# A change to a kernel

A Trainium2 kernel in Tile. Each change is traced through the code before it is run; then its result is given, and at the end why.

## The inputs

From the reference program:

~~~python
D_MODEL = 1024
BATCH = 1
SEQ = 512
DEPTH = 1
DEC_BATCH = 1
DEC_SEQ = 2048
PAST_LEN = 128
HEAD_DIM = 64
DIFF_HEADS = D_MODEL // (4 * HEAD_DIM)
DIFF_VDIM = 2 * HEAD_DIM
DIFF_WIDTH = DIFF_HEADS * DIFF_VDIM
SWA_HEADS = D_MODEL // (2 * HEAD_DIM)
SWA_KV_HEADS = SWA_HEADS // 4
SWA_GROUP = SWA_HEADS // SWA_KV_HEADS
SWA_WIDTH = SWA_HEADS * HEAD_DIM
MIX_WIDTH = DIFF_WIDTH + SWA_WIDTH
WINDOW = 128
BLOCK = 128
QBLOCK = 128
N_EXPERTS = 16
EXPERT_FF = 1024
CAPACITY_FACTOR = 2
ROPE_THETA = 10000.0
EPS = 1e-6
W_DQ = DIFF_HEADS * 2 * HEAD_DIM
W_DK = DIFF_HEADS * 2 * HEAD_DIM
W_DV = DIFF_WIDTH
W_SQ = SWA_HEADS * HEAD_DIM
W_SK = SWA_KV_HEADS * HEAD_DIM
W_SV = SWA_KV_HEADS * HEAD_DIM
IN_WIDTH = W_DQ + W_DK + W_DV + W_SQ + W_SK + W_SV
kernel_name = "hymba_diff_band_gqa_expert_choice_encoder"
_drawn_inputs = setup_inputs
def setup_inputs(seed: int = 0) -> dict:
    key = jax.random.key(seed)
    ks = jax.random.split(key, 24)
    f32 = jnp.float32
    nrm = lambda k, shape, s: jax.random.normal(k, shape, f32) * s
    gain = lambda k, shape: 1.0 + 0.05 * jax.random.normal(k, shape, f32)
    return {
        "x_prompt": nrm(ks[0], (BATCH, SEQ, D_MODEL), 1.0),
        "x_sample": nrm(ks[1], (DEC_BATCH, DEC_SEQ, D_MODEL), 1.0),
        "attn_norm": gain(ks[2], (DEPTH, D_MODEL)),
        "w_in": nrm(ks[3], (DEPTH, D_MODEL, IN_WIDTH), D_MODEL ** -0.5),
        "diff_q_norm": gain(ks[4], (DEPTH, HEAD_DIM)),
        "diff_k_norm": gain(ks[5], (DEPTH, HEAD_DIM)),
        "lambda_q1": nrm(ks[6], (DEPTH, HEAD_DIM), 0.1),
        "lambda_k1": nrm(ks[7], (DEPTH, HEAD_DIM), 0.1),
        "lambda_q2": nrm(ks[8], (DEPTH, HEAD_DIM), 0.1),
        "lambda_k2": nrm(ks[9], (DEPTH, HEAD_DIM), 0.1),
        "diff_subln": gain(ks[10], (DEPTH, DIFF_VDIM)),
        "swa_q_norm": gain(ks[11], (DEPTH, HEAD_DIM)),
        "swa_k_norm": gain(ks[12], (DEPTH, HEAD_DIM)),
        "swa_sink": nrm(ks[13], (DEPTH, SWA_HEADS), 0.5),
        "w_out": nrm(ks[14], (DEPTH, MIX_WIDTH, D_MODEL), MIX_WIDTH ** -0.5),
        "ffn_norm": gain(ks[15], (DEPTH, D_MODEL)),
        "w_router": nrm(ks[16], (DEPTH, D_MODEL, N_EXPERTS), D_MODEL ** -0.5),
        "w_gate": nrm(ks[17], (DEPTH, N_EXPERTS, D_MODEL, EXPERT_FF), D_MODEL ** -0.5),
        "w_up": nrm(ks[18], (DEPTH, N_EXPERTS, D_MODEL, EXPERT_FF), D_MODEL ** -0.5),
        "w_down": nrm(ks[19], (DEPTH, N_EXPERTS, EXPERT_FF, D_MODEL), EXPERT_FF ** -0.5),
    }
def setup_inputs(seed=0):
    import zlib
    import numpy as np
    out = dict(_drawn_inputs(seed))
    spreads = {}
    factors = {'lambda_q1': 87.24,
     'lambda_k2': 100.924,
     'swa_q_norm': 6.672,
     'swa_k_norm': 8.0,
     'swa_sink': 8.0,
     'lambda_k1': 3.313}
    for name, (base, spread) in spreads.items():
        noise = np.random.default_rng([zlib.crc32(name.encode()), seed]).standard_normal(out[name].shape)
        drawn = base * np.exp(spread * noise) if base else spread * noise
        out[name] = __import__('jax').numpy.asarray(drawn.astype(out[name].dtype))
    for name, factor in factors.items():
        out[name] = (out[name] * factor).astype(out[name].dtype)
    return out
~~~

## The kernel

This version passes the check below. Parts that the changes do not touch are left out, as marked.

~~~python
import math
from contextlib import ExitStack
import concourse.bass as bass
import concourse.tile as tile
from concourse import mybir
from concourse.masks import make_identity
F32 = mybir.dt.float32
F32R = mybir.dt.float32r
BF = mybir.dt.bfloat16
I32 = mybir.dt.int32
AF = mybir.ActivationFunctionType
OP = mybir.AluOpType
AX = mybir.AxisListType.X
PSUM = bass.MemoryType.PSUM
DRAM = bass.MemoryType.DRAM
P = 128
D = 1024
KD = D // P
HD = 64
NS, NP = 16, 4
NB = NS + NP
T = NB * P
HEADS = 4
E = 16
CS, CP = 256, 64
# ... lines 26 to 31 left out
class Plan:
# ... lines 33 to 39 left out
    def op(s, turn, engine, length, f, *args, r=(), w=(), ring=None):
        i = len(s.ops)
        deps = {s.last[k] for k in [*r, *w] if k in s.last}
        for k in w:
            deps |= s.readers.pop(k, set())
            s.last[k] = i
        for name, n, key in s.listed(ring):
            keys = s.rings.setdefault(name, [])
            if keys:
                deps |= set(keys[-1][1][:1])
            if len(keys) >= n:
                deps |= set(keys[-n][1])
            keys.append((key, []))
        for k in r:
            s.readers.setdefault(k, set()).add(i)
        for keys in s.rings.values():
            for key, users in keys:
                if key in r or key in w:
                    users.append(i)
        s.ops.append((engine, length, f, args, deps - {i}, turn))
        return i
    def run(s):
        n = len(s.ops)
        after = [[] for _ in range(n)]
# ... lines 64 to 68 left out
        for i in range(n):
            if not left[i]:
                wait.setdefault(s.ops[i][0], []).append(i)
        order = []
        for _ in range(n):
# ... lines 74 to 84 left out
            for j in after[i]:
# ... lines 86 to 88 left out
                if not left[j]:
                    wait.setdefault(s.ops[j][0], []).append(j)
        for t, i in sorted(order):
            s.ops[i][2](*s.ops[i][3])
def hybrid_encoder_kernel(tc, a, out_s, out_p):
    nc = tc.nc
    ctx = ExitStack()
    def pool(stack, name, bufs=1, space=None, side=None):
        if space is DRAM:
            return stack.enter_context(tc.tile_pool(name=name, bufs=bufs, space=space))
        kw = {} if space is None else {"space": space}
        if side is not None:
            kw["side"] = side
        return stack.enter_context(tc.tile_pool(name=name, bufs=bufs, reuse_waits="tile", **kw))
    with ctx:
# ... lines 104 to 107 left out
        q_d = dram.tile([HEADS, 2, P, T], F32, name="q_d")
        k_d = dram.tile([HEADS, 2, P, T], F32, name="k_d")
        v_d = dram.tile([T, 512], F32, name="v_d")
        do_d = dram.tile([T, 512], F32, name="do_d")
        so_d = dram.tile([512, T], F32, name="so_d")
# ... lines 113 to 117 left out
        ident = cst.tile([P, P], F32, name="ident")
# ... lines 119 to 133 left out
        def split_w(hi, lo, raw, gain=None):
            if gain is None:
                nc.scalar.activation(hi, raw, AF.Copy)
                nc.vector.tensor_sub(lo, raw, hi.bitcast(F32))
            else:
                nc.scalar.activation(hi, raw, AF.Copy, scale=gain)
                nc.vector.scalar_tensor_tensor(lo, raw, gain, hi.bitcast(F32), op0=OP.mult, op1=OP.subtract)
        def mm3(out, xh, xl, wh, wl, start, stop):
            nc.tensor.matmul(out, xh, wh, start=start, stop=False)
            nc.tensor.matmul(out, xh, wl, start=False, stop=False)
            nc.tensor.matmul(out, xl, wh, start=False, stop=stop)
        def posblk(b):
            return b if b < NS else b - NS
        with ExitStack() as st:
# ... lines 148 to 164 left out
                return [(p or xsp).tile([P, KD, P], F32R, name=f"x{c}", bufs=1 if p else 2) for c in "hl"]
# ... lines 166 to 181 left out
                raw = wr.tile([P, 4, 512], F32, name="wraw")
# ... lines 183 to 190 left out
                    t = xtp.tile([P, NS, HD], F32, name="cs", tag="xtok")
# ... lines 192 to 244 left out
                hl = wk.tile([P, HEADS, 2, P], F32R, name="hl")
# ... lines 246 to 248 left out
            def store_pairs(dst, q, b):
                pk = ps1.tile([P, HEADS, P], F32, name="pk", tag="pk")
                hl = split_pairs(pk, q, HEADS)
                nc.sync.dma_start(dst[:, :, :, b * P:(b + 1) * P].rearrange("h s p t -> p (h s) t"),
                                  hl.rearrange("p h s t -> p (h s) t").bitcast(F32))
            def zt(tag="z"):
                return ps.tile([P, 512], F32, name=tag, tag=tag)
# ... lines 256 to 293 left out
            cs = load_cs()
            raws.append(load_w(a["w_in"][1], 1, True))
            xt = load_xtok(0)
# ... lines 297 to 314 left out
            xt = load_xtok(1)
# ... lines 316 to 320 left out
            for k in range(KD):
                for b in range(2):
                    mm_k(Z[b, 1], X[b], W[1], k)
                if k == 2:
                    store_pairs(q_d, R[0, 0][0], 0)
                    stats(1, xt)
                    xt = load_xtok(2)
                    norm_now(1, 0)
                    rope_now(2, 0)
                if k == 5:
                    store_pairs(q_d, R[1, 0][0], 1)
                    stats(2, xt)
                    xt = load_xtok(3)
# ... lines 334 to 349 left out
            xt = load_xtok(4)
# ... lines 351 to 375 left out
            RING = 4
            SQ, SV, SM, RK, RQ, M8, PS, PT, PO, BO = ({} for _ in range(10))
            for b in range(3, NB):
# ... lines 379 to 410 left out
                if b + 2 < NB:
                    xt = load_xtok(b + 2)
# ... lines 413 to 418 left out
                if b == NB - 2:
                    cs = load_cs()
# ... lines 421 to 431 left out
            def values(b, z):
# ... lines 433 to 449 left out
            def store_k(b):
                t1, f, G = RK[b]
                kd = smp.tile([P, 2, 2, HD], F32, name="kd", bufs=2)
# ... lines 453 to 455 left out
            def store_k2(b):
# ... lines 457 to 460 left out
                tok = slice(sl * P, (sl + 1) * P)
# ... lines 462 to 484 left out
            def window(b):
                first, last = (0, NS - 1) if b < NS else (NS, NB - 1)
                lo_b, hi_b = max(b - 1, first), min(b + 1, last)
                return lo_b, hi_b - lo_b + 1
            def band_s(b, h):
                lo_b, nk = window(b)
                keys = slice(lo_b % RING * P, (lo_b % RING + nk) * P)
# ... lines 492 to 538 left out
                    PT[b, c] = ptp.tile([P, 2, 3, 2, P], F32R, name="pt")
                nc.scalar.activation(PT[b, c][:, 0, :nk, i], PS[b, h][:, :nk], AF.Copy)
            def band_l(b, h):
                nk = window(b)[1]
                c, i = divmod(h, 2)
                pt = PT[b, c]
                nc.vector.tensor_sub(pt[:, 1, :nk, i], PS.pop((b, h))[:, :nk], pt[:, 0, :nk, i].bitcast(F32))
            def band_v(b, c):
                lo_b, nk = window(b)
                g = c // 2
                pt = PT.pop((b, c))
                if c % 2 == 0:
                    PO[b, g] = ps1.tile([P, 2, 2, P], F32, name="po", tag="po")
# ... lines 552 to 557 left out
            def band_o(b, g, i):
                po = PO[b, g].rearrange("p c i t -> p (c i) t")
# ... lines 560 to 588 left out
            events = []
            clock = [0]
            def at(dt, f, *args):
                events.append((clock[0] + dt, len(events), f, args))
            def tick(dt):
                clock[0] += dt
                while True:
                    due = [e for e in events if e[2] is not None and e[0] <= clock[0]]
                    if not due:
                        return
                    e = min(due, key=lambda e: e[:2])
                    events[e[1]] = (e[0], e[1], None, None)
                    e[2](*e[3])
# ... lines 602 to 619 left out
            def band_ops(b, h):
                c, g, odd = h // 2, h // 4, h % 2
                s, m, t, pt, po, o = (b, h, "s"), (b, h, "m"), (b, h, "t"), (b, c, "pt"), (b, g, "po"), (b, g, "o")
# ... lines 623 to 642 left out
            def band(b):
                for h in range(8):
                    for dt, _, _, _, _, _, f, *args in band_ops(b, h):
                        at(5 * h + dt, f, b, *args)
            def drain():
                left = {(f, args) for _, _, f, args in events if f is not None}
                ops = [(40 * b + 5 * h + op[0], b, h, op) for b in range(NB - 3, NB) for h in range(8) for op in band_ops(b, h)]
                pl = Plan()
                for i, (e, d) in enumerate((("pe", 0.45), ("act", 1.0), ("dve", 1.1))):
                    pl.op(0, e, d, store_qi, NB - 1, i, w=[("q", NB - 1)])
                for _, b, h, (_, e, d, r, w, ring, f, *args) in sorted(ops, key=lambda op: op[0]):
                    if b > NB - 3 or (f, (b, *args)) in left:
                        pl.op(8 * b + h, e, d, f, b, *args, r=[*r, (b, "m8")], w=w, ring=ring)
# ... lines 656 to 661 stand in the diff
                next_x(1, i)
            part_k(0)
            xr[2] = load_xr(2)
            for b in range(1, NB):
                if b + 2 < NB:
                    xr[b + 2] = load_xr(b + 2)
                if b + 1 < NB:
                    for i in range(4):
                        at(4 + 8 * i, next_x, b + 1, i)
                if b >= 2:
                    band(b - 2)
                part_k(b)
                part_q(b)
# ... lines 675 to 690 stand in the diff
                        nc.sync.dma_start(t[r * HD:(r + 1) * HD, c].bitcast(F32), src[:, c])
            def load_keys(h):
                k = (kp1 if h % 2 else kp0).tile([P, 2, 2, NS * P], F32R, name="kd")
                load_k(k, k_d[h, :, :, :NS * P].rearrange("s (c d) t -> d c s t", d=HD))
                keys[h] = k
            def load_values(h):
                v = vp.tile([P, NS, P], F32, name="vd")
                nc.sync.dma_start(v, v_d[:NS * P, h * P:(h + 1) * P].rearrange("(b p) d -> p b d", p=P))
                values[h] = v
            def load_queries(h, i):
                q = queries[h, i] = qp.tile([P, 2, 4 * P], F32R, name="qd")
# ... lines 702 to 715 stand in the diff
                def __init__(u, n, h, i):
                    u.n, u.h, u.i, u.nb = n, h, i, NP if u.small else NS
                    u.S = {}
                def keys(u, c, hl, k0):
                    return keys[u.h][:, c, hl, k0:k0 + 512]
# ... lines 721 to 727 stand in the diff
                    c, half = divmod(j, 2)
                    s = u.S[j] = pss.tile([P, 1024], F32, name="s")
                    for jj in range(2):
                        u.qk(s[:, jj * 512:(jj + 1) * 512], c, half * 1024 + jj * 512)
                def m(u, j):
                    if j == 0:
                        u.mx = wk.tile([P, 2, 3], F32, name="cmx")
                    m = u.mx[:, j // 2]
                    nc.vector.tensor_reduce(m[:, j % 2:j % 2 + 1], u.S[j], axis=AX, op=OP.max)
                    if j % 2:
                        nc.vector.tensor_scalar(m[:, 2:], m[:, 0:1], m[:, 1:2], -SCALE, op0=OP.max, op1=OP.mult)
                def exp(u, j):
                    c, half = divmod(j, 2)
                    if j == 0:
# ... lines 742 to 748 stand in the diff
                    u.r = wk.tile([P, 2], F32, name="cr")
                    nc.vector.tensor_add(u.r, u.sm[:, :, 0], u.sm[:, :, 1])
                    u.ratio()
                def ratio(u):
# ... lines 753 to 755 left out
                def combine_v(u):
                    p0, p1 = (u.pr[c][:, :VW] for c in range(2))
                    nc.vector.scalar_tensor_tensor(p0, p1, u.r[:, 1:2], p0, op0=OP.mult, op1=OP.add)
                def combine_p(u, i):
                    p0, p1 = (u.pr[c] if u.small else u.pr[c][:, VW:] for c in range(2))
                    if i == 0:
                        nc.gpsimd.tensor_scalar(p1, p1, u.r[:, 1:2], 1.0, op0=OP.mult, op1=OP.mult)
                    else:
                        nc.gpsimd.tensor_tensor(p0, p0, p1, op=OP.add)
                def t(u, g):
                    u.pt = ps1.tile([P, 4, P], F32, name="cpt")
                    for j in range(4):
                        kb = 4 * g + j
# ... lines 769 to 779 stand in the diff
                def fin(u, i):
                    if i == 0:
                        u.o = wk.tile([P, P], F32, name="co")
                        nc.vector.tensor_scalar(u.o, u.po, u.rs[:, 0:1], None, op0=OP.mult)
                    elif i == 1:
                        u.ss = wk.tile([P, 3], F32, name="css")
                        nc.scalar.activation(wk.tile([P, P], F32, name="csq", bufs=2), u.o, AF.Square,
                                             accum_out=u.ss[:, 0:1])
                    elif i == 2:
# ... lines 789 to 793 left out
                def store(u, late):
                    b = u.i + (NS if u.small else 0)
                    (nc.gpsimd if late else nc.sync).dma_start(do_d[b * P:(b + 1) * P, u.h * P:(u.h + 1) * P], u.o)
                def plan(u, pl):
                    k, q = ("k", u.h), ("q", u.h, u.i // 4)
                    op = lambda kind, *a, **kw: pl.op(u.n + TURN[kind], *a, **kw)
                    s, m, p, r = ([(u, x, j) for j in range(4)] for x in "smpr")
                    for c in range(2):
                        for j in range(2 * c, 2 * c + 2):
                            op(f"q{j}", "pe", 0.87, u.q, j, r=[k, q], w=[s[j]], ring=("s", 3, s[j]))
# ... lines 804 to 810 stand in the diff
                    op("c", "pool", 2.9, u.combine_p, 1, r=[p[2], p[3]], w=[p[1]])
                    u.plan_out(op, ("v", u.h), p)
                def plan_out(u, op, v, p):
                    t, a, o, f = (u, "t"), (u, "a"), (u, "o"), (u, "f")
                    for g in range(u.nb // 4):
                        op(f"t{g}", "pe", 0.44, u.t, g, r=p[:1] if g == 0 else p[:2], w=[t], ring=("t", 1, t))
                        op(f"a{g}", "act", 0.5, u.tc, g, r=[t], w=[(a, g)], ring=None if g else ("a", 2, (a, g)))
                        op(f"o{g}", "pe", 0.87, u.pv, g, r=[(a, g), (a, 0), v], w=[o], ring=None if g else ("o", 1, o))
# ... lines 819 to 829 stand in the diff
                    u.mx = wk.tile([P, 2], F32, name="pmx")
# ... lines 831 to 891 stand in the diff
        slots = keep.tile([P, NS, E], F32, name="slots")
# ... lines 893 to 909 stand in the diff
            cmp = wk.tile([P, size], F32, name="cmp" + nm, tag="cmp" + nm, bufs=1).bitcast(BF)
            cmp = cmp[:, :nj * nb * E].rearrange("p (j b e) -> p j b e", j=nj, b=nb)
            t = wk.tile([P, nj, E], F32, name="t" + nm, bufs=1)
            r = wk.tile([P, E], I32, name="r" + nm, bufs=1)
            base = wk.tile([P, nj, E], I32, name="base" + nm, bufs=1)
            nc.vector.memset(th, 0)
            cf = cand.bitcast(F32)
            def over(x):
                return x[:, None, :].to_broadcast([P, nj, E])
            for i in range(30 // bits):
# ... lines 920 to 925 left out
                nc.vector.tensor_tensor(cmp, aff[:, None].to_broadcast([P, nj, nb, E]),
                                        cf[:, :, None, :].to_broadcast([P, nj, nb, E]), op=OP.is_ge)
                if i:
                    nc.vector.tensor_tensor(th, th, r, op=OP.bitwise_or)
                if bit:
# ... lines 931 to 938 stand in the diff
                with nc.allow_low_precision(reason="sums of at most seven equal powers of two are exact"):
                    nc.vector.tensor_reduce(r, t.rearrange("p j e -> p e j"), axis=AX, op=OP.add)
            nc.vector.tensor_tensor(th, th, r, op=OP.bitwise_or)
            thb = th.bitcast(F32)[:, None, :].to_broadcast([P, nb, E])
            m = wk.tile([P, 2, nb, E], BF, name="gteq" + nm, bufs=1)
            nc.vector.tensor_tensor(m[:, 0], aff, thb, op=OP.is_gt)
            nc.vector.tensor_tensor(m[:, 1], aff, thb, op=OP.is_equal)
            yield
            n = 2 * nb * E
# ... lines 948 to 954 stand in the diff
            nc.scalar.activation(run[0], sums(ones), AF.Copy)
            st, cur = 1, 0
            while st < nb:
                x, y = run[cur], run[1 - cur]
                eng.tensor_tensor(y[:, :, st:], x[:, :, st:], x[:, :, :nb - st], op=OP.add)
                eng.tensor_copy(y[:, :, :st], x[:, :, :st])
                st, cur = 2 * st, 1 - cur
            if nb == NS:
                for _ in range(3):
# ... lines 964 to 988 left out
        def w_load():
            i = state["load"]
            if i < len(chunks):
                raw = wrw.tile([P, 2048], F32, name="wraw")
                nc.sync.dma_start(raw, chunks[i])
                state["raw"][i] = raw
                state["load"] += 1
        def w_split():
            i = state["split"]
            if i < len(chunks):
                hi = wsp.tile([P, 2048], F32R, name="whi")
                lo = wsp.tile([P, 2048], F32R, name="wlo")
# ... lines 1001 to 1034 stand in the diff
            def slow(b):
# ... lines 1036 to 1042 stand in the diff
                lo = wk.tile([P, KD, P], F32R, name="ntl", bufs=1)
                split_w(hi, lo, pt)
# ... lines 1045 to 1059 stand in the diff
                out, n2d, r, aff = where(b)
                h = H[b]
                nc.sync.dma_start(out[r * P:(r + 1) * P, :], h)
                s = wk.tile([P, 3], F32, name="dst")
                n2 = wk.tile([P, D], F32, name="n2", bufs=1)
                nc.scalar.activation(n2, h, AF.Square, accum_out=s[:, 0:1])
                nc.vector.tensor_scalar(s[:, 1:2], s[:, 0:1], 1.0 / D, EPS, op0=OP.mult, op1=OP.add)
                pow_mhalf(s[:, 2:3], s[:, 1:2], 1)
                if slow(b):
                    nc.scalar.activation(n2, h, AF.Copy, scale=s[:, 2:3])
# ... lines 1070 to 1072 left out
                if b == NB - 1:
                    slot()
                nc.sync.dma_start(n2d[r * P:(r + 1) * P, :], n2)
# ... lines 1076 to 1082 stand in the diff
                                         start=(j == 0 and k == 0), stop=(j == 1 and k == KD - 1))
                lt = wk.tile([2 * E, P], F32, name="lt", bufs=1)
                nc.scalar.activation(lt, pr[:2 * E, :P], AF.Copy)
                RT[b] = pr, lt
            def router_2(b):
                out, n2d, r, aff = where(b)
                pr, lt = RT.pop(b)
                nc.tensor.transpose(pr[:, P:P + 2 * E], lt, ident[:2 * E, :2 * E])
                lg = wk.tile([P, E], F32, name="lg")
                sm = wk.tile([P, 4], F32, name="dsm")
                nc.vector.tensor_copy(lg, pr[:, P + E:P + 2 * E])
                nc.vector.tensor_add(lg, lg, pr[:, P:P + E])
                nc.vector.tensor_reduce(sm[:, 0:1], lg, axis=AX, op=OP.max)
                nc.vector.tensor_scalar(sm[:, 1:2], sm[:, 0:1], -1.0, None, op0=OP.mult)
# ... lines 1097 to 1124 stand in the diff
                if gens:
                    try:
# ... lines 1127 to 1158 stand in the diff
                    w_load()
                    w_load()
                if b == NB - 1:
                    w_split()
                    w_split()
                    w_load()
# ... lines 1165 to 1170 stand in the diff
            ps = pool(st, "psE", 2, PSUM)
            NT = NTOK
            groups = [(0, P), (P, P), (2 * P, CP)]
            class Exp:
                pass
            def onehot_s(x, b0=0, b1=NS):
                if b0 == 0:
                    x.oh = wk.tile([P, NS, CS], BF, name="oh", bufs=1)
                for b in range(b0, b1):
                    nc.vector.tensor_scalar(x.oh[:, b, :], iota_s, slots[:, b, x.e:x.e + 1], None, op0=OP.is_equal)
            def onehot_p(x):
                x.ohp = wk.tile([P, NP, 2 * CP], BF, name="ohp", bufs=1)
                for b in range(NP):
                    nc.vector.tensor_scalar(x.ohp[:, b, :], iota_p, slotp[:, b, x.e:x.e + 1], None, op0=OP.is_equal)
            def pick(x, g0, g1):
                e = x.e
                if g0 == 0:
# ... lines 1188 to 1194 stand in the diff
                    for b in range(nb):
                        lhs = x.oh[:, b, gi * P:(gi + 1) * P] if gi < 2 else x.ohp[:, b, :]
                        rhs = (auxs if gi < 2 else auxp)[:, b, e, :]
                        nc.tensor.matmul(pav[:, gi, :5], lhs, rhs, start=(b == 0), stop=(b == nb - 1))
                gs = slice(g0, g1)
# ... lines 1200 to 1212 left out
            def first_turn(x, q):
                if q < 4:
                    pt = ps.tile([P, 2, 2 * P], F32, name="pt0", tag=f"gu{q % 2}")
                    ks, ts = slice(2 * q, 2 * q + 2), slice(0, 2 * P)
                else:
                    pt = ps.tile([P, KD, CP], F32, name="pt0", tag="dn")
# ... lines 1219 to 1226 left out
            def turn(x, k):
                if k == 0:
                    new_x(x)
                pt = ps.tile([P, 512], F32, name="pt", bufs=1)
# ... lines 1231 to 1234 left out
            def gate_up(x, f, mid):
                wh, wl = state["w"].pop(x.e * 12 + f)
                wh = wh.rearrange("p (s k f) -> p s k f", s=2, f=P)
                wl = wl.rearrange("p (s k f) -> p s k f", s=2, f=P)
# ... lines 1239 to 1256 left out
            def down(x, half):
# ... lines 1258 to 1260 left out
                for gi in range(3):
                    p = ps.tile([P, 512], F32, name="dn")
                    for f in range(KD):
                        wh, wl = ws[f // 4]
# ... lines 1265 to 1309 left out
            for e in range(E):
# ... lines 1311 to 1313 left out
                x.hl = xp.tile([P, KD, 2 * P], F32R, name="hl", bufs=1)
# ... lines 1315 to 1332 left out
def _layout(inputs):
# ... lines 1334 to 1352 left out
    cs = np.stack([np.cos(ang), np.sin(ang) * sgn]).astype(np.float32)
# ... lines 1354 to 1370 left out
~~~

## The check

Each version is built for the chip and then run in the instruction-level simulator with its race detector on. The run must end, and the outputs must be finite and agree with the reference within bounds. A version can fail by a data race, a semaphore race, a deadlock, NaN or inf, wrong values, a read of memory that it has not written, or a refusal by the build. The simulator fills memory that was never written with NaN and refuses most reads of bytes that still belong to an earlier tile. Tile gives a tile its slot at its first write; tiles of one tag take their slots in the order in which the code first writes them, while other ready work may be reordered; a deadlock over slots is found when the kernel is built.

## Change 1, to the kernel above

~~~diff
--- before.py
+++ after.py
@@ -656,6 +656,7 @@
                     else:
                         pl.place(ring)
                 pl.run()
+                events.clear()
             part_q(0)
             store_pairs(k_d, R[NB - 1, 1][0], NB - 1)
             for i in range(4):
@@ -675,16 +676,18 @@
                 part_v(b)
             drain()
         wrw = pool(ctx, "wrE", 2, side="right")
+        stay = ExitStack()
+        kp1 = pool(stay, "kC1")
+        kp0 = pool(stay, "kC0")
+        mxp = pool(stay, "mxD", 2)
         with ExitStack() as st:
-            pp = pool(st, "pC", 3)
-            kp1 = pool(st, "kC1")
-            kp0 = pool(st, "kC0")
-            qp = pool(st, "qC", 4)
+            qp = pool(st, "qC", 2)
+            pp = pool(st, "pC", 2)
             vp = pool(st, "vC", 2)
             wk = pool(st, "wkC", 6)
             pss = pool(st, "psC", 3, PSUM)
             ps1 = pool(st, "psC1", 1, PSUM)
-            keys, values, queries = {}, {}, {}
+            keys, values, queries, prompts = {}, {}, {}, {}
             def load_k(t, src):
                 for r in range(2):
                     for c in range(2):
@@ -702,14 +705,16 @@
                 for s in range(2):
                     nc.sync.dma_start(q[s * HD:(s + 1) * HD].bitcast(F32),
                                       q_d[h, s, :, 4 * i * P:4 * (i + 1) * P].rearrange("(c d) t -> d c t", d=HD))
-            def load_prompt_keys():
-                k = kp1.tile([P, 2, 2 * HEADS, NP * P], F32R, name="kd")
-                load_k(k, k_d[:, :, :, NS * P:].rearrange("h s (c d) t -> d c (h s) t", d=HD))
-                keys["p"] = k
-            def load_prompt_values():
-                v = vp.tile([P, NP, HEADS * P], F32, name="vd")
-                nc.sync.dma_start(v, v_d[NS * P:, :].rearrange("(b p) d -> p b d", p=P))
-                values["p"] = v
+            def load_prompt(h):
+                t = pp.tile([P, 6, NP * P], F32R, name="ph")
+                k = t[:, :4].rearrange("p (c s) n -> p c s n", c=2)
+                load_k(k, k_d[h, :, :, NS * P:].rearrange("s (c d) t -> d c s t", d=HD))
+                for s in range(2):
+                    nc.sync.dma_start(t[s * HD:(s + 1) * HD, 4:].bitcast(F32),
+                                      q_d[h, s, :, NS * P:].rearrange("(c d) t -> d c t", d=HD))
+                v = pp.tile([P, NP, P], F32, name="pv")
+                nc.sync.dma_start(v, v_d[NS * P:, h * P:(h + 1) * P].rearrange("(b p) d -> p b d", p=P))
+                prompts[h] = k, t[:, 4:], v
             VW = 768
             class Unit:
                 small = False
@@ -721,7 +726,8 @@
                 def values(u, kb):
                     return values[u.h][:, kb, :]
                 def qk(u, s, c, k0):
-                    q = queries[u.h, (NS if u.small else u.i) // 4][:, c, u.i % 4 * P:(u.i % 4 + 1) * P]
+                    q = prompts[u.h][1] if u.small else queries[u.h, u.i // 4]
+                    q = q[:, c, u.i % 4 * P:(u.i % 4 + 1) * P]
                     for hl in range(2):
                         nc.tensor.matmul(s, q, u.keys(c, hl, k0), start=(hl == 0), stop=(hl == 1))
                 def q(u, j):
@@ -742,7 +748,7 @@
                         u.pr = {}
                         u.sm = wk.tile([P, 2, 2], F32, name="csum")
                     if half == 0:
-                        u.pr[c] = pp.tile([P, NS * P], F32, name=f"p{c}")
+                        u.pr[c] = pp.tile([P, NS * P], F32, name=f"p{c}", bufs=3 - c)
                     nc.scalar.activation(u.pr[c][:, half * 1024:(half + 1) * 1024], u.S.pop(j), AF.Exp,
                                          bias=u.mx[:, c, 2:], scale=SCALE, accum_out=u.sm[:, c, half:half + 1])
                 def sums(u):
@@ -769,11 +775,11 @@
                         nc.tensor.transpose(u.pt[:, j, :], u.pr[0][:, kb * P:(kb + 1) * P], ident)
                 def tc(u, g):
                     if g == 0:
-                        u.aT = pp.tile([P, NS, P], F32, name="aT", bufs=2)
+                        u.aT = pp.tile([P, u.nb, P], F32, name="aT", bufs=2)
                     nc.scalar.activation(u.aT[:, 4 * g:4 * g + 4, :], u.pt, AF.Copy)
                 def pv(u, g):
                     if g == 0:
-                        u.po = ps1.tile([P, P], F32, name="cpo")
+                        u.po = ps1.tile([P, 512], F32, name="cpo")[:, :P]
                     for j in range(4):
                         kb = 4 * g + j
                         nc.tensor.matmul(u.po, u.aT[:, kb, :], u.values(kb), start=(kb == 0), stop=(kb == u.nb - 1))
@@ -804,7 +810,7 @@
                             op(f"m{j}", "dve", 1.15 + 0.25 * (j % 2), u.m, j, r=[s[j]] + m[:j], w=[m[j]])
                         for j in range(2 * c, 2 * c + 2):
                             op(f"e{j}", "act", 1.1, u.exp, j, r=[s[j], m[2 * c], m[2 * c + 1]] + p[:j], w=[p[j]],
-                               ring=None if j % 2 else (f"p{c}", 3, p[j]))
+                               ring=None if j % 2 else (f"p{c}", 3 - c, p[j]))
                     op("r", "dve", 0.5, u.sums, r=p, w=[r[0]])
                     op("v", "dve", 0.95, u.combine_v, r=[r[0], p[2], p[3]], w=[p[0]])
                     op("c", "pool", 1.8, u.combine_p, 0, r=[r[0]], w=[p[2], p[3]])
@@ -819,11 +825,11 @@
                     for i, (e, d) in enumerate((("dve", 0.27), ("act", 0.3), ("dve", 0.13), ("pool", 0.5), ("dve", 0.27))):
                         op("f", e, d, u.fin, i, r=[o] if i == 0 else [], w=[f])
                     late = u.h == HEADS - 1 and u.i >= u.nb - 4
-                    op("f", "pool" if late else "sp", 1.1 if late else 0.1, u.store, late, r=[f])
+                    op("f", "pool" if late else "sp", 1.1 if late else 0.1, u.store, late, r=[f], w=[("st", u.n)])
             class Prompt(Unit):
                 small = True
                 def q(u):
-                    u.S = pss.tile([P, 2, 512], F32, name="s", tag="s")
+                    u.S = pss.tile([P, 2, 512], F32, name="s", bufs=1)
                     for c in range(2):
                         u.qk(u.S[:, c], c, 0)
                 def m(u):
@@ -831,61 +837,118 @@
                     nc.vector.tensor_reduce(u.mx, u.S, axis=AX, op=OP.max)
                     nc.vector.tensor_scalar(u.mx, u.mx, -SCALE, None, op0=OP.mult)
                 def keys(u, c, hl, k0):
-                    return keys["p"][:, c, 2 * u.h + hl]
+                    return prompts[u.h][0][:, c, hl]
                 def values(u, kb):
-                    return values["p"][:, kb, u.h * P:(u.h + 1) * P]
+                    return prompts[u.h][2][:, kb, :]
                 def exp(u):
-                    u.pr = [pp.tile([P, NS * P], F32, name=f"p{c}")[:, :NP * P] for c in range(2)]
+                    u.pr = [pp.tile([P, NP * P], F32, name=f"p{c}") for c in range(2)]
                     u.r = wk.tile([P, 2], F32, name="cr")
                     for c in range(2):
                         nc.scalar.activation(u.pr[c], u.S[:, c], AF.Exp, bias=u.mx[:, c:c + 1], scale=SCALE,
                                              accum_out=u.r[:, c:c + 1])
-                def plan(u, pl):
-                    s, m, p = (u, "s"), (u, "m"), (u, "p")
-                    op = lambda kind, *a, **kw: pl.op(u.n, *a, **kw)
-                    op("q", "pe", 0.87, u.q, r=["kp", ("q", u.h, NS // 4)], w=[s], ring=("s", 3, s))
-                    op("m", "dve", 1.3, u.m, r=[s], w=[m])
-                    op("e", "act", 1.2, u.exp, r=[s, m], w=[p], ring=[("p0", 3, p), ("p1", 3, p)])
-                    op("r", "dve", 0.35, u.ratio, w=[p])
-                    op("c", "pool", 0.75, u.combine_p, 0, w=[p])
-                    op("c", "pool", 1.2, u.combine_p, 1, w=[p])
-                    u.plan_out(op, "vp", [p])
+                def start(u):
+                    u.q()
+                    u.m()
+                    at(2, u.exp)
+                    at(3, u.ratio)
+                    for i in range(2):
+                        at(3, u.combine_p, i)
+                    at(11, u.t, 0)
+                    at(11, u.tc, 0)
+                    at(12, u.pv, 0)
+                    for i, dt in enumerate((12, 12, 14, 14, 16)):
+                        at(dt, u.fin, i)
+                    at(16, u.store, False)
+            def load_wo(c, h):
+                raw = wo_raw[c, h] = wrw.tile([P, 2048], F32, name="wraw")
+                nc.sync.dma_start(raw.rearrange("p (k n) -> p k n", k=4),
+                                  a["w_out"].rearrange("(k p) n -> p k n", p=P)[:, 4 * h:4 * h + 4, c * 512:(c + 1) * 512])
+            def new_wo(c):
+                wo[c] = (kp0, kp1)[c].tile([P, 2, KD, 512], F32R, name="wo", tag="kd")
+            def split_wo_h(c, h, k):
+                if h == k == 0:
+                    new_wo(c)
+                nc.scalar.activation(wo[c][:, 0, 4 * h + k], wo_raw[c, h][:, k * 512:(k + 1) * 512], AF.Copy)
+            def split_wo_l(c, h, k, eng):
+                eng.tensor_tensor(wo[c][:, 1, 4 * h + k], wo_raw[c, h][:, k * 512:(k + 1) * 512],
+                                  wo[c][:, 0, 4 * h + k].bitcast(F32), op=OP.subtract)
+            def load_mx(b):
+                tok = slice(b * P, (b + 1) * P)
+                mix = mxp.tile([P, 512], F32, name="mix")
+                nc.sync.dma_start(mix, do_d[tok, :])
+                mixT = mxp.tile([P, 4, P], F32, name="mixT")
+                nc.sync.dma_start(mixT, so_d[:, tok].rearrange("(k p) t -> p k t", p=P))
+                return mix, mixT
+            def load_res(b):
+                xt = mxp.tile([P, D], F32, name="xres")
+                nc.sync.dma_start(xt, a["x"][b * P:(b + 1) * P, :])
+                H[b] = xt
+            def mt_tiles():
+                return [mxp.tile([P, KD, P], F32R, name=f"mt{c}") for c in "hl"]
+            def first_mx():
+                MX[0], MX[1] = load_mx(0), load_mx(1)
+                load_res(0)
+            def first_t():
+                MT[0] = mt_tiles()
+                first["t"] = ps1.tile([P, 4, P], F32, name="cpt")
+                for k in range(4):
+                    nc.tensor.transpose(first["t"][:, k, :], MX[0][0][:, k * P:(k + 1) * P], ident)
+            def first_split(i):
+                src = first["t"] if i < 2 else MX[0][1]
+                hi, lo = (t[:, i // 2 * 4:i // 2 * 4 + 4] for t in MT[0])
+                if i % 2 == 0:
+                    nc.scalar.activation(hi, src, AF.Copy)
+                else:
+                    (nc.vector if i == 1 else nc.gpsimd).tensor_tensor(lo, src, hi.bitcast(F32), op=OP.subtract)
+            def first_out(k):
+                if k == 0:
+                    first["o"] = pss.tile([P, 1024], F32, name="s")[:, :512]
+                mm3(first["o"], MT[0][0][:, k, :], MT[0][1][:, k, :], wo[0][:, 0, k], wo[0][:, 1, k], k == 0, k == KD - 1)
+            def first_add():
+                nc.vector.tensor_add(H[0][:, :512], first["o"], H[0][:, :512])
+            H, N2, NT_, MT, MX, RT, first = ({} for _ in range(7))
+            wo, wo_raw = {}, {}
             TURN = dict(a0=-0.01, a1=-0.49, a2=0.61, a3=0.45, c=-1.42, e0=2.6, e1=2.66, e2=-0.18, e3=-0.49, f=-0.45, m0=0.03, m1=-3.4, m2=3.71, m3=1.29, o0=3.18, o1=1.34, o2=7.13, o3=1.53, q0=0.59, q1=1.65, q2=1.38, q3=-2.66, r=-0.28, t0=2.07, t1=-1.63, t2=1.25, t3=0.21, v=0.48)
             pl = Plan()
             def plan_queries(h, i):
-                pl.op(-1, "load", 2, load_queries, h, i, w=[("q", h, i)], ring=("qd", 4, ("q", h, i)))
+                pl.op(-1, "load", 2, load_queries, h, i, w=[("q", h, i)], ring=("qd", 2, ("q", h, i)))
             def plan_keys(h):
                 pl.op(-1, "load", 20, load_keys, h, w=[("k", h)], ring=(f"kd{h % 2}", 1, ("k", h)))
             def plan_values(h):
                 pl.op(-1, "load", 5, load_values, h, w=[("v", h)], ring=("vd", 2, ("v", h)))
-            pl.op(-1, "load", 8, load_prompt_keys, w=["kp"], ring=("kd1", 1, "kp"))
-            plan_queries(0, NS // 4)
-            plan_queries(1, NS // 4)
-            pl.op(-1, "load", 4, load_prompt_values, w=["vp"], ring=("vd", 2, "vp"))
-            plan_queries(2, NS // 4)
-            plan_queries(3, NS // 4)
+            stream = [(h, i) for h in range(HEADS) for i in range(NS // 4)]
+            plan_queries(*stream.pop(0))
             plan_keys(0)
-            stream = [(h, i) for h in range(HEADS) for i in range(NS // 4)]
-            n = 0
-            for h in range(HEADS):
-                for i in range(NP):
-                    Prompt(n, h, i).plan(pl)
-                    n += 1
-                if stream and h:
-                    plan_queries(*stream.pop(0))
             plan_values(0)
+            plan_queries(*stream.pop(0))
             plan_keys(1)
-            plan_queries(*stream.pop(0))
+            late = NS * (HEADS - 1)
             for h in range(HEADS):
                 for i in range(NS):
-                    Unit(n, h, i).plan(pl)
-                    n += 1
+                    if h * NS + i == late + NS - 3:
+                        pl.op(-1, "load", 2, first_mx, w=["mx"], r=[("st", late + j) for j in range(4)])
+                        pl.op(late + NS - 4, "pe", 0.44, first_t, r=["mx"], w=["mt"], ring=("t", 1, "mt"))
+                        for j, (e, d) in enumerate((("act", 0.5), ("dve", 0.6), ("act", 0.6), ("pool", 1.25))):
+                            pl.op(late + NS - 4, e, d, first_split, j, r=["mx", "mt"] + [("ms", j - 1)] * (j % 2), w=[("ms", j)])
+                    Unit(h * NS + i, h, i).plan(pl)
                     if i % 4 == 3 and stream:
                         plan_queries(*stream.pop(0))
                     if i == 3 and h + 1 < HEADS:
                         if h:
                             plan_keys(h + 1)
                         plan_values(h + 1)
+            for c in range(2):
+                for h in range(2):
+                    raw = ("wr", c, h)
+                    pl.op(-1, "load", 3, load_wo, c, h, w=[raw], ring=("wr", 2, raw))
+                    for k in range(0 if c else 4):
+                        hi, n = ("wh", h, k), late + 4 + 4 * h + k
+                        pl.op(n, "act", 0.6, split_wo_h, c, h, k, r=[raw, ("wh", 0, 0)], w=[hi], ring=None if h + k else ("kd0", 1, hi))
+                        pl.op(n, "pool", 1.25, split_wo_l, c, h, k, nc.gpsimd, r=[raw, hi], w=[("wl", h, k)])
+            for k in range(KD):
+                pl.op(late + NS + 8, "pe", 0.64, first_out, k, r=[("wl", 1, 3), ("ms", 3 if k > 3 else 1)], w=["out"],
+                      ring=None if k else ("s", 3, "out"))
+            pl.op(late + NS + 8, "dve", 0.6, first_add, r=["out", "mx"])
             pl.run()
         affs = keep.tile([P, NS, E], F32, name="affs")
         affp = keep.tile([P, NP, E], F32, name="affp")
@@ -893,17 +956,12 @@
         slotp = keep.tile([P, NP, E], F32, name="slotp")
         auxs = keep.tile([P, NS, E, 5], BF, name="auxs")
         auxp = keep.tile([P, NP, E, 5], BF, name="auxp")
-        wsp = pool(ctx, "wsE", 3)
-        tk = pool(ctx, "topk")
-        pst = pool(ctx, "psT", 1, PSUM)
+        tk = pool(ctx, "topk", side="right")
         bits = 3
         nj = (1 << bits) - 1
         steps = tk.tile([P, 30 // bits, nj], I32, name="steps")
-        for i in range(30 // bits):
-            for j in range(nj):
-                nc.gpsimd.memset(steps[:, i, j:j + 1], (j + 1) << (30 - bits * (i + 1)))
         def choose(aff, slot, nb, C, nm):
-            wk, ps = tk, pst
+            wk = tk
             th = wk.tile([P, E], I32, name="th" + nm, bufs=1)
             cand = wk.tile([P, nj, E], I32, name="cand" + nm, bufs=1)
             size = max(2 * nj, 16) * nb * E // 4
@@ -931,8 +989,7 @@
                     nc.vector.tensor_tensor(base, over(th), steps[:, i + 1, :, None].to_broadcast([P, nj, E]),
                                             op=OP.bitwise_or)
                 yield
-                cnt = ps.tile([P, 512], F32, name="cnt")
-                cv = cnt[:, :nj * E].rearrange("p (j e) -> p j e", e=E)
+                cv = small_ps()[:, :nj * E].rearrange("p (j e) -> p j e", e=E)
                 for b in range(nb):
                     nc.tensor.matmul(cv, ones, cmp[:, :, b, :], start=(b == 0), stop=(b == nb - 1))
                 nc.vector.tensor_scalar(t, cv, float(C), float(1 << bit), op0=OP.is_ge, op1=OP.mult)
@@ -948,7 +1005,7 @@
             run = wk.tile([P, size], F32, name="run" + nm, tag="cmp" + nm, bufs=1)
             run = [run[:, i * n:(i + 1) * n].rearrange("p (s b e) -> p s b e", s=2, b=nb) for i in range(2)]
             def sums(lhs):
-                x = ps.tile([P, 512], F32, name="cnt")[:, :n].rearrange("p (s b e) -> p s b e", s=2, e=E)
+                x = small_ps()[:, :n].rearrange("p (s b e) -> p s b e", s=2, e=E)
                 nc.tensor.matmul(x, lhs, m, start=True, stop=True)
                 return x
             eng = nc.gpsimd if nb == NS else nc.vector
@@ -1001,34 +1058,23 @@
                 split_w(hi, lo, state["raw"].pop(i))
                 state["w"][i] = (hi, lo)
                 state["split"] += 1
+        rest = ExitStack()
+        pp = pool(rest, "hD", 2, side="right")
         with ExitStack() as st:
             wp = pool(st, "wD")
-            mxp = pool(st, "mxD", 2)
             wk = pool(st, "wkD", 2)
-            ps = pool(st, "psD", 1, PSUM)
-            woh = wp.tile([P, KD, D], F32R, name="woh")
-            wol = wp.tile([P, KD, D], F32R, name="wol")
+            ps = pss = ps1 = pool(st, "psD", 1, PSUM)
+            def small_ps():
+                return ps.tile([P, 512], F32, name="cpo")
             ffn_g = wp.tile([P, D], F32, name="ffn_g")
             wrr = wp.tile([P, KD, E], F32, name="wrr")
             wrh = wp.tile([P, KD, 2, E], F32R, name="wrh")
-            def load_mx(b):
-                tok = slice(b * P, (b + 1) * P)
-                mix = mxp.tile([P, 512], F32, name="mix", bufs=3)
-                nc.sync.dma_start(mix, do_d[tok, :])
-                mixT = mxp.tile([P, 4, P], F32, name="mixT", bufs=3)
-                nc.sync.dma_start(mixT, so_d[:, tok].rearrange("(k p) t -> p k t", p=P))
-                return mix, mixT
-            def load_res(b):
-                xt = mxp.tile([P, D], F32, name="xres", bufs=3)
-                nc.sync.dma_start(xt, a["x"][b * P:(b + 1) * P, :])
-                H[b] = xt
             def split_m(mx):
-                hi = wk.tile([P, KD, P], F32R, name="mth")
-                lo = wk.tile([P, KD, P], F32R, name="mtl")
-                pt = ps.tile([P, KD, P], F32, name="dpt", bufs=2)
+                hi, lo = mt_tiles()
+                pt = ps.tile([P, 4, P], F32, name="cpt")
                 for k in range(4):
                     nc.tensor.transpose(pt[:, k, :], mx[0][:, k * P:(k + 1) * P], ident)
-                split_w(hi[:, :4], lo[:, :4], pt[:, :4])
+                split_w(hi[:, :4], lo[:, :4], pt)
                 nc.scalar.activation(hi[:, 4:], mx[1], AF.Copy)
                 nc.gpsimd.tensor_sub(lo[:, 4:], mx[1], hi[:, 4:].bitcast(F32))
                 return hi, lo
@@ -1036,7 +1082,7 @@
                 return NS <= b < NB - 1
             def split_n(b):
                 src = N2[b]
-                pt = ps.tile([P, KD, P], F32, name="dpt", bufs=2)
+                pt = ps.tile([P, KD, P], F32, name="dpt")
                 for k in range(KD):
                     nc.tensor.transpose(pt[:, k, :], src[:, k * P:(k + 1) * P], ident)
                 hi = wk.tile([P, KD, P], F32R, name="nth", bufs=1)
@@ -1045,15 +1091,13 @@
                 NT_[b] = hi, lo
             def where(b):
                 return (out_s, n2s_d, b, affs) if b < NS else (out_p, n2p_d, b - NS, affp)
-            H, N2, NT_, MT, MX, RT = ({} for _ in range(6))
-            def outproj(b, c, at):
+            def outproj(b, c):
                 mh, ml = MT[b]
                 cs = slice(c * 512, (c + 1) * 512)
                 o = ps.tile([P, 512], F32, name="do", bufs=2)
                 for k in range(KD):
-                    mm3(o, mh[:, k, :], ml[:, k, :], woh[:, k, cs], wol[:, k, cs], k == 0, k == KD - 1)
-                    for f in at.get(k, ()):
-                        f()
+                    mm3(o, mh[:, k, :], ml[:, k, :], wo[c][:, 0, k], wo[c][:, 1, k], k == 0, k == KD - 1)
+                    tick(1)
                 h = H[b]
                 nc.vector.tensor_add(h[:, cs], o, h[:, cs])
             def norm2(b):
@@ -1076,7 +1120,7 @@
                 N2[b] = n2
             def router(b):
                 nh, nl = NT_[b]
-                pr = ps.tile([P, 512], F32, name="dr")
+                pr = small_ps()
                 for j, n in enumerate((nh, nl)):
                     for k in range(KD):
                         nc.tensor.matmul(pr[:2 * E, :P], wrh[:, k].rearrange("p s e -> p (s e)"), n[:, k, :],
@@ -1097,28 +1141,12 @@
                 nc.scalar.activation(lg, lg, AF.Exp, bias=sm[:, 1:2], accum_out=sm[:, 2:3])
                 nc.vector.reciprocal(sm[:, 3:4], sm[:, 2:3])
                 nc.vector.tensor_scalar(aff[:, r, :], lg, sm[:, 3:4], None, op0=OP.mult)
-            MX[0] = load_mx(0)
-            MX[1] = load_mx(1)
-            load_res(0)
             bcast_row(ffn_g, a["ffn_norm"], D)
             nc.sync.dma_start(wrr, a["w_router"].rearrange("(k p) e -> p k e", p=P))
-            wo_raw = []
-            def load_wo(c, h):
-                raw = wrw.tile([P, 2048], F32, name="wraw")
-                nc.sync.dma_start(raw.rearrange("p (k n) -> p k n", k=4),
-                                  a["w_out"].rearrange("(k p) n -> p k n", p=P)[:, 4 * h:4 * h + 4, c * 512:(c + 1) * 512])
-                return raw
-            def split_wo(raw, c, h):
+            for h in range(2):
                 for k in range(4):
-                    cs = slice(c * 512, (c + 1) * 512)
-                    split_w(woh[:, 4 * h + k, cs], wol[:, 4 * h + k, cs], raw[:, k * 512:(k + 1) * 512])
-            wo_raw = [load_wo(0, h) for h in range(2)]
-            MT[0] = split_m(MX[0])
-            for h in range(2):
-                split_wo(wo_raw[h], 0, h)
-            wo_raw = [load_wo(1, h) for h in range(2)]
-            for h in range(2):
-                split_wo(wo_raw[h], 1, h)
+                    split_wo_h(1, h, k)
+                    split_wo_l(1, h, k, nc.vector)
             split_w(wrh[:, :, 0, :], wrh[:, :, 1, :], wrr)
             gens = []
             def slot():
@@ -1127,32 +1155,52 @@
                         next(gens[0])
                     except StopIteration:
                         gens.pop(0)
+            for h in range(2):
+                load_prompt(h)
+            for i in range(30 // bits):
+                for j in range(nj):
+                    at(40 + i, nc.gpsimd.memset, steps[:, i, j:j + 1], (j + 1) << (30 - bits * (i + 1)))
             for b in range(NB + 1):
                 if b + 2 < NB:
                     MX[b + 2] = load_mx(b + 2)
                 if b + 1 < NB:
                     load_res(b + 1)
-                if b < NB:
-                    outproj(b, 0, {2: [slot]})
+                if b == 0:
+                    for j in range(HEADS * NP):
+                        at(14 + 18 * j, lambda j=j: Prompt(0, j // NP, j % NP).start())
+                    for h in range(2, HEADS):
+                        at(72 * h - 50, load_prompt, h)
+                if b == NS + 1:
+                    rest.close()
+                    wsp = pool(ctx, "wsE", 3, side="right")
+                if b >= 1:
+                    if slow(b - 1):
+                        at(12, split_n, b - 1)
+                    if b < NB:
+                        t = 15 if slow(b - 1) else 13
+                        at(t, router, b - 1)
+                        at(t + 2, router_2, b - 1)
+                    if b == NS:
+                        at(16, lambda: gens.append(choose(affs, slots, NS, CS, "s")))
+                at(3, slot)
+                at(10, slot)
+                if b < NB - 1:
+                    at(17, slot)
+                if b == 0:
+                    tick(8)
+                elif b < NB:
+                    outproj(b, 0)
                 if b >= 1 and not slow(b - 1):
                     split_n(b - 1)
+                tick(1)
                 if b + 1 < NB:
                     MT[b + 1] = split_m(MX[b + 1])
-                slot()
+                tick(1)
                 if b < NB:
-                    at = {}
-                    if b:
-                        k = 4 if slow(b - 1) else 2
-                        at = {1: [lambda: split_n(b - 1)]} if slow(b - 1) else {}
-                        at[k] = [lambda: router(b - 1)]
-                        at[k + 2] = [lambda: router_2(b - 1)]
-                    if b == NS:
-                        at[5] = [lambda: gens.append(choose(affs, slots, NS, CS, "s"))]
-                    if b < NB - 1:
-                        at[6] = at.get(6, []) + [slot]
-                    outproj(b, 1, at)
+                    outproj(b, 1)
                     norm2(b)
                 else:
+                    tick(8)
                     router(b - 1)
                     router_2(b - 1)
                 if b == NB - 3:
@@ -1165,6 +1213,10 @@
                     w_load()
             gate_parts(affs, auxs, NS, "s")
             gate_parts(affp, auxp, NP, "p")
+        stay.close()
+        pst = pool(ctx, "psT", 1, PSUM)
+        def small_ps():
+            return pst.tile([P, 512], F32, name="cnt")
         with ExitStack() as st:
             wk = pool(st, "wkE", 2)
             xp = pool(st, "xE", 2)
@@ -1188,7 +1240,7 @@
                     x.idx = wk.tile([P, 3], I32, name="idx")
                     x.gate = wk.tile([P, 3], F32, name="gate")
                     x.xes = {}
-                pa = pst.tile([P, 512], F32, name="cnt")
+                pa = small_ps()
                 pav = pa[:, :24].rearrange("p (g c) -> p g c", g=3)
                 for gi in range(g0, g1):
                     nb = NS if gi < 2 else NP
~~~

### Trace

1. Hunks in order.
 - `drain` gains `events.clear()`.
 - A new `stay` stack holds `kC1`, `kC0` and `mxD` (2). `qC` goes from 4 to 2 and `pC` from 3 to 2.
 - `load_prompt(h)` replaces the two prompt loaders.
 - `qk` takes prompt queries from `prompts`. `p1` drops to 2 slots and `aT` becomes `[P, u.nb, P]`. `cpo` is a whole bank.
 - The store op writes `("st", n)`.
 - `Prompt` becomes event-driven. The plan gains w_out loads and splits plus block 0's half projection.
 - `topk` moves right and counts use `small_ps`.
 - `psD` serves `ps`, `pss` and `ps1`. `hD` is closed at `NS + 1`, where `wsE` opens.
 - The D loop runs on `at`/`tick`. `psT` opens after D.

2. Events. `at` stores `len(events)` as the index that `tick` later overwrites. Could clearing break it? The clear comes after `pl.run()`, outside any `tick`, so new entries count from 0 and stale band callbacks cannot fire. The old loop rebound `at = {}`; that line is gone. Closed.

3. PSUM, attention: `s` 3 x 2 banks, `cpt` 1, `cpo` 1, total 8. `first["t"]` uses tag `cpt` and `first["o"]` tag `s`, so nothing is added. D: `cpo` 1, `cpt` 1, `dpt` 2, `do` 2, `s` 2 (bufs=1), total 8. `psT` opens after `psD` ends. Fits.

4. SBUF, attention, per partition.
 - kC 65536.
 - mxD 2 x (2048+2048+4096+4096+4096) = 32768.
 - qC 8192.
 - pC 24576+16384+16384 = 57344.
 - vC 16384 and wrE 16384. Running sum 196608.
 - wkC: `co` 512 and about five padded 32-byte tiles, times 6, is 4032; `csq` 1024. Sum 201664.
 - keep, the printed tiles: 1024+256+1024+256+2560+640 = 5760. Sum 207424.

 Against about 208 KiB, about 5,400 remain for the constants and the left-out `keep` tiles. `ident` is 512; lines 119 to 133 are left out, with ones, the triangle and the iotas presumably a few KiB. Tight, but the printed lines show no overflow. In D, the weights stay 64 KiB, mix storage goes from 24+16 to 32 KiB, and prompt work adds about 2.5 KiB. On the right, `hD` is 24576 (`ph`) + 4096 (`pv`) + 8192 (`p0`, `p1`) + 4096 (`aT`) = 40960, below the 49152 of `wsE` that takes its place. D is smaller than before.

5. Pool order. Left: `stay`, then `st`; `st` ends first, then `stay.close()`. Right: `wrE`, `topk`, `hD`; `rest.close()` pops the top and `wsE` takes its place. The stacks nest.

6. Planned rings. Is `p1` at 2 matched? The ring is `3 - c` and the tile `bufs=3 - c`: p0 3, p1 2. `qd` is 2 in both. `wo[0]` takes the `kd` tag of kp0 with `("kd0", 1, hi)`, and its deps are all users of `("k", 2)`, already planned. Size 2*8*512*4 = 32768, the same as keys. `wo[1]` is first written after `pl.run()`, when keys[3] has no later reader. `wr` ring 2: load (1,0) waits for both split groups of (0,0). Closed.

7. `first_out` names only `("wl", 1, 3)`. Could an earlier low part be emitted later and be read unwritten? The picking lines of `run` are left out. `hi(0,k)` needs the earlier raw and has a smaller turn, so it is ready no later than `hi(1,k)`. The same holds on pool. The reader's turn is `late + 24`, against at most `late + 11` for the splits. A turn-and-readiness order puts all eight first. Closed, with that reliance.

8. Block 0. `first_mx` reads `("st", late + 0..3)`, which covers head 3 of blocks 0 and 1; older heads lie 16 or more units earlier in the ring chain. `first_split` on pool (i=3) reads `MX[0][1]`, SBUF; i=1 on vector reads PSUM plus SBUF, one PSUM input. The Trainium skill's PSUM page bars GpSimd from PSUM and a second PSUM input on VectorE; neither happens. Every split reads "mt", so the next `cpt` user waits for them. `first_out` k<4 needs ms1, which needs ms0; k>3 needs ms3. `first_add` fills H[0] columns 0:512, the loop does `tick(8)` in place of `outproj(0, 0)`, and `outproj(0, 1)` fills the rest.

9. Clock. One block is 8+1+1+8 = 18. Prompt j starts at 14+18j, with exp at +2, ratio and combines at +3, `t` at +11, `pv` at +12 and store at +16. So the store falls in block j+1 at local 12. Head 3: j=12 stores block 16's rows in loop 13, and `load_mx(16)` is called at loop 14. j=13: loop 14 against 15. j=14: 15 against 16. j=15: 16 against 17. Each store precedes its load in code by a few ticks, and Tile orders the DRAM tile.

10. Prompt slots. `load_prompt(2)` at 94: head 0's last `pv` is at 14+54+12 = 80. `load_prompt(3)` at 166: head 1's last `pv` is at 14+126+12 = 152. Head 2 starts at 158 and head 3 at 230. `rest.close()` comes at 17*18 = 306, while the last store is at 14+270+16 = 300. Closed.

11. Prompt data. `ph` planes 0:4 are filled by `load_k` on both 64-partition halves; planes 4: receive hi queries on one half and lo on the other, as in `load_queries`. Shapes agree at [64, 2, 512]. `prompts[h][0][:, c, hl]` is 512 wide. `aT` and `pv` are 4 blocks, matching `nb = NP`. All bytes are written before reading.

12. One-slot `cpo`: can a holder be cut across? Router holds it over local 13 to 15, or 15 to 17 when slow. Prompt `pv` is at local 8 with `fin` 0 directly after. Slots come at 3, 10 and, for b < NB - 1, 17 (at b = NB - 1 `norm2` calls `slot` instead), and at a tie on 17 `router_2` was queued first, so it runs first. In `choose`, the count matmuls and the reading `tensor_scalar` lie between the same two yields. Lines 964 to 988 are left out. `cpt`: prompt `t` and `tc` are adjacent at local 7, and `split_m` does not overlap them. No cycle over slots.

13. Router order: at b=16, router 15 runs at 13, router_2 at 15, `choose` is appended at 16 and the slot fires at 17, so `affs` is complete. A slow block has `split_n` at 12 before router at 15. At b < NB, others split after `outproj(b, 0)`, local 8. At b=NB the tick total is 10, so both slots fire and no router event was queued. `steps` memsets run at 40 to 49, block 2, long before use. `mix`, `xres` and `mth` at 2 slots hold only blocks b and b+1. `wsp` is first needed at b=17 or later by the visible calls. `small_ps` is rebound before experts run.

14. Weighing. No fault found. The riskiest access is the last prompt rows, stored at loop 16 and read by `load_mx(19)` at loop 17; `at(16, u.store, False)` with the 18-tick block closes it. The remaining doubts are the left-out constants in the attention SBUF sum and the hidden parts of `choose` and `run`. Forecast: the version passes.

Verdict before the run: it passes the check (chance of passing: 81 in 100).

### Result

The version passed the check.

## Why change 1 passed

A near version produced NaN or inf:

~~~text
NonfiniteError: do_d_68 has 16384 nan elements, 25%
~~~

From that version to this one:

~~~diff
--- before.py
+++ after.py
@@ -926,9 +926,9 @@
             for h in range(HEADS):
                 for i in range(NS):
-                    if h * NS + i == late + NS - 1:
-                        pl.op(-1, "load", 2, first_mx, w=["mx"], r=[("st", late + i) for i in range(4)])
-                        pl.op(late + NS - 2, "pe", 0.44, first_t, r=["mx"], w=["mt"], ring=("t", 1, "mt"))
-                        for i, (e, d) in enumerate((("act", 0.5), ("dve", 0.6), ("act", 0.6), ("pool", 1.25))):
-                            pl.op(late + NS - 2, e, d, first_split, i, r=["mx", "mt"] + [("ms", i - 1)] * (i % 2), w=[("ms", i)])
+                    if h * NS + i == late + NS - 3:
+                        pl.op(-1, "load", 2, first_mx, w=["mx"], r=[("st", late + j) for j in range(4)])
+                        pl.op(late + NS - 4, "pe", 0.44, first_t, r=["mx"], w=["mt"], ring=("t", 1, "mt"))
+                        for j, (e, d) in enumerate((("act", 0.5), ("dve", 0.6), ("act", 0.6), ("pool", 1.25))):
+                            pl.op(late + NS - 4, e, d, first_split, j, r=["mx", "mt"] + [("ms", j - 1)] * (j % 2), w=[("ms", j)])
                     Unit(h * NS + i, h, i).plan(pl)
                     if i % 4 == 3 and stream:
~~~

The place that most easily breaks is the nested loop inside `for i in range(NS)`, placed just before `Unit(h * NS + i, h, i).plan(pl)`. A Python `for` leaves its variable at the last value. The rule is Python's own; that the name is reused is read from the code.

The near version writes `for i, (e, d) in enumerate(...)` over four entries, so `i` is 3 afterwards. Its condition holds at `late + NS - 1`, where `i` was 15. The next line therefore plans `Unit(late + 3, 3, 3)` a second time, and the unit for head 3, block 15 is never planned.

Its 128 x 128 part of `do_d` stays unwritten. The message fits: 16384 elements are 128 x 128, and 25% of the [128, 512] that `load_mx(15)` reads into `mix` is one head's columns. The message names the tensor; that this is head 3 of block 15 follows from the code.

The passing version uses `j` for the inner loop, so at `late + NS - 3` the value of `i` is still 13 and every unit is planned once. The comprehension variable does not leak in either version. The earlier trigger alone would not cure it: with the inner `i` kept, block 13 would be lost instead (not run).

On a chip. No chip run of this version is shown, and a pass in the simulator leaves that open.

The trace in hindsight. The forecast was right. No single step decided it; steps 6 and 8 to 12 closed the rings, the first block and the prompt timing, but none asked which value of `i` reaches `Unit` after the inserted loop.

Step 13 is false in "`mix`, `xres` and `mth` at 2 slots hold only blocks b and b+1": `load_mx(b + 2)` runs at the start of loop b while `MX[b + 1]` is still to be split, so `mix` holds b+1 and b+2.

The pass settles the step 4 doubt over the left-out constants. Step 7 rested on the hidden picking lines of `run`, and step 12 on hidden parts of `choose`; neither failed in this run.

To carry over. When a planning loop gains a nested loop ahead of a line that uses the outer index, check that the inner loop does not rebind that index, and count that every (head, block) unit is planned once.
